# A change to a kernel

A Trainium2 kernel in raw Bass. Each change is traced through the code before it is run; then its result is given, and at the end why.

## The inputs

From the reference program:

~~~python
D_MODEL = 2048
BATCH = 1
SEQ = 256
DEPTH = 2
HEAD_DIM = 128
D_MIX = D_MODEL
N_HEADS_A = 10
N_HEADS_B = 6
N_HEADS_C = 8
N_HEADS_D = 8
IDX_HEADS = 16
IDX_DIM = 64
TOPK_MAX = 256
DILATED = ((128, 1), (512, 4), (2048, 16))
BLOCK = 128
ROPE_THETA = 10000.0
EPS = 1e-6
A_Q = N_HEADS_A * HEAD_DIM
IDX_Q = IDX_HEADS * IDX_DIM
B_W = N_HEADS_B * HEAD_DIM
C_W = N_HEADS_C * HEAD_DIM
D_W = N_HEADS_D * HEAD_DIM
SPLIT0 = (A_Q, HEAD_DIM, HEAD_DIM, IDX_Q, IDX_DIM, IDX_HEADS, B_W, B_W, B_W, D_MIX)
SPLIT1 = (C_W, C_W, C_W, D_W, D_W, D_W, N_HEADS_D, D_MIX)
IN0 = sum(SPLIT0)
IN1 = sum(SPLIT1)
F32 = jnp.float32
DEPTH_2 = 1
GDN_HEADS = 8
GDN_HEAD_DIM = 128
GDN_WIDTH = GDN_HEADS * GDN_HEAD_DIM
GDN_CONV = 4
GDN_CHUNK = 64
RWKV_HEAD_DIM = 64
RWKV_HEADS = 16
RWKV_WIDTH = RWKV_HEADS * RWKV_HEAD_DIM
RWKV_DECAY_LORA = 96
RWKV_ICLR_LORA = 96
RWKV_SHIFT_COLS = 3 * RWKV_WIDTH + RWKV_DECAY_LORA + RWKV_ICLR_LORA
RWKV_LN_EPS = 64e-5
S5_GROUP = 16
S5_WIDTH = 1024
def setup_inputs(seed=0):
    out = dict(first_inputs(seed))
    for name, value in second_inputs(seed + 1).items():
        if name != "x":
            out[name + "_2"] = value
    return out
def setup_inputs(seed=0):
    import zlib
    import numpy as np
    out = dict(_drawn_inputs(seed))
    spreads = {}
    factors = {}
    for name, (base, spread) in spreads.items():
        noise = np.random.default_rng([zlib.crc32(name.encode()), seed]).standard_normal(out[name].shape)
        drawn = base * np.exp(spread * noise) if base else spread * noise
        out[name] = __import__('jax').numpy.asarray(drawn.astype(out[name].dtype))
    for name, factor in factors.items():
        out[name] = (out[name] * factor).astype(out[name].dtype)
    return out
~~~

## The kernel

This version passes the check below. Parts that the changes do not touch are left out, as marked.

~~~python
from contextlib import ExitStack
import numpy as np
import concourse.bass as bass
from concourse import mybir
F32 = mybir.dt.float32
F32R = mybir.dt.float32r
ALU = mybir.AluOpType
ACT = mybir.ActivationFunctionType
AX_X = mybir.AxisListType.X
P = 128
SEQ = 256
MT = SEQ // P
# ... lines 13 to 22 left out
    def sb(self, name, shape, dt=F32):
        return self.stack.enter_context(self.nc.sbuf_tensor(f"{self.name}_{name}", shape, dt))
    def ps(self, name, shape):
        bank = self.stack.enter_context(self.nc.psum_tensor(f"{self.name}_{name}", [P, 512], F32))
# ... lines 27 to 41 left out
        self.eng, self.sem, self.last = eng, sem, 0
# ... lines 43 to 49 left out
def bcast_rows(ap, n=P):
    return ap.rearrange("(a w) -> a w", a=1).broadcast_to([n, ap.shape[0]])
def gemm(nc, ph, W, out, residual=None):
# ... lines 53 to 85 left out
    def load(sp):
        def one(cur, prev):
            if cur is None:
                return
            s, n, c0, w = cur
            for q in range(Q):
                sp.wait_ge(lo_done[q], n * 2 + (s + 1))
                sp.dma_start(raw[:, s * Q + q, :, 0:w], Wv[:, q * KQ:(q + 1) * KQ, bass.ds(c0, w)]).then_inc(raw_full[s * Q + q], 16)
        walk(sp, one)
    def products(pe):
        def one(cur, prev):
            if cur is None:
                return
            s, n, c0, w = cur
# ... lines 100 to 110 left out
        for q in range(Q):
            pe.sem_inc(used[q], 1)
        walk(pe, one)
    def scalar(act):
        def one(cur, prev):
            if cur is not None:
                s, n, c0, w = cur
                for q in range(Q):
                    act.wait_ge(raw_full[s * Q + q], (n + 1) * 16)
                    act.wait_ge(used[q], n * 2 + (s + 1))
                    nc.scalar.copy(hi[:, q, :, 0:w], raw[:, s * Q + q, :, 0:w]).then_inc(hi_done[q], 1)
            if prev is not None:
                s, n, c0, w = prev
                if residual is None:
                    act.wait_ge(used[Q - 1], n * 2 + (s + 2))
                    act.wait_ge(stored[s], (n + 1) * 16)
                    nc.scalar.copy(stage[:, s, 0, 0:w], acc[s][0][:, 0:w]).then_inc(act_staged[s], 1)
                    act.wait_ge(act_staged[s], n + 2)
                act.wait_ge(dve_staged[s], n + 2)
                act.dma_start(outv[:, :, bass.ds(c0, w)], stage[:, s, :, 0:w]).then_inc(stored[s], 16)
        for s in range(2):
            act.sem_inc(stored[s], 16)
            act.sem_inc(act_staged[s], 1)
# ... lines 134 to 136 left out
    def vector(dve):
        def one(cur, prev):
            if cur is not None:
                s, n, c0, w = cur
# ... lines 141 to 144 left out
            if prev is not None:
                s, n, c0, w = prev
# ... lines 147 to 157 left out
    def start(dve):
        for q in range(Q):
            dve.sem_inc(lo_done[q], 2)
        for s in range(2):
            dve.sem_inc(dve_staged[s], 1)
    return dict(load=load, products=products, scalar=scalar, vector=vector, start=start, aT=(aT_hi, aT_lo), stage=stage)
class Steps:
    def __init__(self, eng, sem):
        self.eng, self.own, self.count = eng, sem, {}
    def link(self, ins):
        self.tell(ins, self.own)
    def tell(self, ins, sem, wait=True):
        n = self.count.get(id(sem), 0) + 1
        self.count[id(sem)] = n
        ins.then_inc(sem, 1)
        if wait:
            self.eng.wait_ge(sem, n)
class Turner:
    def __init__(self, nc, ph, ident, name="turn"):
        self.nc, self.ident = nc, ident
        self.bank = [ph.ps(f"{name}{b}", [P, 4, P]) for b in range(2)]
# ... lines 179 to 194 left out
    def copy(self, eng, jobs):
        for srcs, dst, ready in jobs:
            eng.wait_ge(self.turned, self.n_copy + 1)
            rows, cols = srcs[0].shape[0], srcs[0].free_size()
            src = self.bank[self.n_copy % 2][0:cols, 0:len(srcs), 0:rows]
            if eng is self.nc.scalar:
                self.nc.scalar.copy(dst, src).then_inc(self.copied, 1)
            else:
                self.nc.vector.tensor_copy(dst, src).then_inc(self.copied, 1)
            self.n_copy += 1
    def copy_hi(self, act, jobs):
        for j, (srcs, (hi, lo), ready) in enumerate(jobs):
            act.wait_ge(self.turned, j + 1)
            self.nc.scalar.copy(hi, self.bank[j % 2]).then_inc(self.hi_copied, 1)
# ... lines 209 to 214 left out
class SoftmaxHeads:
    def __init__(self, nc, ph, ident, units):
        self.nc, self.ident, self.units = nc, ident, units
# ... lines 218 to 269 left out
    def scalar(self, act):
        nc, U = self.nc, self.units
        for u in range(len(U) + 2):
# ... lines 273 to 283 left out
            if 0 <= v < len(U):
# ... lines 285 to 288 left out
                nc.scalar.copy(self.pT[:, v % 2, 0:n, :], self.pT_ps[v % 2][:, 0:n, :]).then_inc(self.pT_copied, 1)
# ... lines 290 to 298 left out
                nc.vector.scalar_tensor_tensor(self.lg[:, u % 2, 0:ns], self.lg_ps[u % 2][:, 0:ns], x["scale"],
                                               x["mask"], x.get("op", ALU.mult), ALU.add).then_inc(self.lg_masked, 1)
# ... lines 301 to 322 left out
def norm_project(nc, name, C, x, g, W, out):
    with Phase(nc, name) as ph:
# ... lines 325 to 328 left out
        ident = ph.sb("ident", [P, P])
        x_in, squares, root, mean, scaled, recip = (ph.sem(s) for s in (
            "x_in", "squares", "root", "mean", "scaled", "recip"))
        turner = Turner(nc, ph, ident)
# ... lines 333 to 335 left out
        with nc.Block() as block:
            @block.sync
            def _(sp):
                sp.dma_start(xt[:, :, :], x.rearrange("(m p) d -> p m d", p=P)).then_inc(x_in, 16)
                sp.dma_start(gt[:, :], bcast_rows(g)).then_inc(x_in, 16)
                sp.dma_start(ident[:, :], C["ident"]).then_inc(x_in, 16)
# ... lines 342 to 349 left out
            def _(act):
# ... lines 351 to 357 left out
                nc.scalar.activation(ss[:, :], rs[:, :], ACT.Sqrt).then_inc(root, 1)
# ... lines 359 to 361 left out
            def _(dve):
# ... lines 363 to 365 left out
                dve.wait_ge(root, 1)
# ... lines 367 to 373 left out
def gated_project(nc, name, C, a, gate, W, x, out):
    K, N = W.shape
    with Phase(nc, name) as ph:
        at = ph.sb("at", [P, MT, K])
        gt = ph.sb("gt", [P, MT, D])
        ident = ph.sb("ident", [P, P])
        x_in, silu, gated, res_in = (ph.sem(s) for s in ("x_in", "silu", "gated", "res_in"))
        turner = Turner(nc, ph, ident)
# ... lines 382 to 384 left out
        with nc.Block() as block:
            @block.sync
            def _(sp):
# ... lines 388 to 390 left out
                sp.dma_start(ident[:, :], C["ident"]).then_inc(x_in, 16)
# ... lines 392 to 403 left out
            def _(act):
                if gate is not None:
                    act.wait_ge(x_in, 16 * loads)
                    for m in range(MT):
                        nc.scalar.activation(gt[:, m, :], gt[:, m, :], ACT.Silu).then_inc(silu, 1)
# ... lines 409 to 411 left out
            def _(dve):
                mm["start"](dve)
                dve.wait_ge(x_in, 16 * loads)
                for m in range(MT):
                    if gate is None:
                        dve.sem_inc(gated, 1)
                    else:
                        dve.wait_ge(silu, m + 1)
# ... lines 420 to 422 left out
HD = 128
N_A, N_B, N_I, DI = 10, 6, 16, 64
# ... lines 425 to 435 left out
def even_mix(nc, name, C, proj, y):
    SC = float(HD) ** -0.5
    with Phase(nc, name) as ph:
# ... lines 439 to 446 left out
        ident = ph.sb("ident", [P, P])
# ... lines 448 to 461 left out
        x_in, const_in, roped, dots_full, dots_relu, added, chosen, own_v, stored = (ph.sem(s) for s in (
            "x_in", "const_in", "roped", "dots_full", "dots_relu", "added", "chosen", "own_v", "stored"))
        turner = Turner(nc, ph, ident)
        prv = proj.rearrange("(m p) n -> p m n", p=P)
        def heads(m, c0, n, w=HD):
# ... lines 467 to 497 left out
        with nc.Block() as block:
            @block.sync
            def _(sp):
                for m in range(MT):
                    sp.dma_start(pr[:, m, :], prv[:, m, 0:EVEN_MIX]).then_inc(x_in, 16)
                for t, c in ((cos, "cos"), (sin, "sin"), (cosi, "cosi"), (sini, "sini"), (causal, "causal"),
                             (band, "band"), (count, "count")):
                    sp.dma_start(t[:, :, :], C[c].rearrange("(m p) n -> p m n", p=P)).then_inc(const_in, 16)
                sp.dma_start(ident[:, :], C["ident"]).then_inc(const_in, 16)
# ... lines 507 to 510 left out
            def _(pe):
                pe.wait_ge(const_in, 128)
# ... lines 513 to 525 left out
            def _(act):
                turner.copy(act, jobs)
                for n, (m, h) in enumerate(dots):
# ... lines 529 to 532 left out
                    nc.scalar.activation(relu[:, n % 4, 0:ns], soft.lg_ps[n % 2][:, 0:ns], ACT.Relu,
                                         scale=float(DI) ** -0.5).then_inc(dots_relu, 1)
                soft.scalar(act)
            @block.vector
            def _(dve):
# ... lines 538 to 540 left out
                dve.wait_ge(const_in, 128)
# ... lines 542 to 578 left out
                dve.sem_inc(chosen, 1)
                soft.vector(dve)
N_C, N_D = 8, 8
# ... lines 582 to 585 left out
def odd_mix(nc, name, C, proj, b_f, y):
# ... lines 587 to 589 left out
    with Phase(nc, name) as ph:
# ... lines 591 to 593 left out
        before = ph.sb("before", [P, P])
        upto = ph.sb("upto", [P, P])
        after = ph.sb("after", [P, P])
        ones = ph.sb("ones", [P, P])
        pick = ph.sb("pick", [N_D, N_D, P])
        ident = ph.sb("ident", [P, P])
# ... lines 600 to 610 left out
        (x_in, const_in, ready, pre, abs_, exp_, cum_full, cum_done, z_full, z_out, l_abs, l_exp, l_ln, l_done,
         r_full, w_arg, w_exp, w_done, oc_full, oc_done, own_v, stored, scaled, z_copied) = (ph.sem(s) for s in (
# ... lines 613 to 615 left out
        turner = Turner(nc, ph, ident)
# ... lines 617 to 633 left out
        with nc.Block() as block:
            @block.sync
            def _(sp):
                for m in range(MT):
                    sp.dma_start(pr[:, m, :], proj.rearrange("(m p) n -> p m n", p=P)[:, m, 0:ODD_MIX]).then_inc(x_in, 16)
                sp.dma_start(bf[:, :], bcast_rows(b_f)).then_inc(const_in, 16)
                sp.dma_start(causal[:, :, :], C["causal"].rearrange("(m p) n -> p m n", p=P)).then_inc(const_in, 16)
                for t, c in ((before, "before"), (upto, "upto"), (after, "after"), (ones, "ones"), (ident, "ident")):
                    sp.dma_start(t[:, :], C[c]).then_inc(const_in, 16)
                sp.dma_start(pick[:, :, :], C["pick"].rearrange("a (b c) -> a b c", b=N_D)).then_inc(const_in, 16)
# ... lines 644 to 648 left out
            def _(pe):
                pe.wait_ge(const_in, 128)
# ... lines 651 to 655 left out
                nc.tensor.matmul(rb[0][:, 1, 0:N_D], upto[:, :], lf[:, 1, :], start=False, stop=True).then_inc(cum_full, 1)
# ... lines 657 to 696 left out
            def _(act):
# ... lines 698 to 702 left out
                A(e1[:, :, :], e1[:, :, :], ACT.Exp, scale=-1.0).then_inc(exp_, 1)
                act.wait_ge(exp_, 1)
                A(e1[:, :, :], e1[:, :, :], ACT.Ln, bias=1.0).then_inc(abs_, 1)
                for i in range(N_C + 1):
                    h = i
                    if h < N_C:
# ... lines 709 to 715 left out
                        A(ez[:, s, :], az[:, s, :], ACT.Exp, scale=-1.0).then_inc(l_exp, 1)
# ... lines 717 to 725 left out
            def _(dve):
# ... lines 727 to 729 left out
                dve.wait_ge(const_in, 128)
# ... lines 731 to 775 left out
G_H, G_W = 8, 1024
# ... lines 777 to 779 left out
O_GZ = 3 * G_W
# ... lines 781 to 787 left out
N_IN = O_GL + 3 * D
QUAD = 4
LEVELS = (2, 4, 8, 16, 32, 64)
class Inverter:
    def __init__(self, nc, ph, joins, banks):
        self.nc, self.joins = nc, joins
# ... lines 794 to 797 left out
    def tensor(self, pe, rnd, lT, m, mT, ident):
        nc, L, HW = self.nc, len(LEVELS), P // 2
        for l, b in enumerate(LEVELS):
# ... lines 801 to 811 left out
            for i in range(2):
# ... lines 813 to 816 left out
                for h in range(QUAD):
                    hc = slice(h * HW, (h + 1) * HW)
                    last = nc.tensor.matmul(self.yb[i][:, hc], mT[i][:, h * P:(h + 1) * P], self.x[:, i, hc], start=True, stop=True)
                last.then_inc(self.y_full, 1)
            for i in range(2):
                pe.wait_ge(self.y_done, step(i) + 1)
                for h in range(QUAD):
                    c = slice(h * P, (h + 1) * P)
                    last = nc.tensor.transpose(self.tb[i][:, c], m[i][:, c], ident)
                last.then_inc(self.t_full, 1)
    def vector(self, dve, rnd, m):
        V, L, HW = self.nc.vector, len(LEVELS), P // 2
        for l, b in enumerate(LEVELS):
            for i in range(2):
                dve.wait_ge(self.x_full, (rnd * L + l) * 2 + i + 1)
                j = self.joins[:, l, :].unsqueeze(1).broadcast_to([P, QUAD, HW])
# ... lines 833 to 839 left out
    def scalar(self, act, rnd, mT):
        for l in range(len(LEVELS)):
            for i in range(2):
                act.wait_ge(self.t_full, (rnd * len(LEVELS) + l) * 2 + i + 1)
                self.nc.scalar.copy(mT[i], self.tb[i]).then_inc(self.t_done, 1)
    def finished(self, eng, rnd):
        eng.wait_ge(self.t_done, 2 * len(LEVELS) * (rnd + 1))
def heads4(ap):
    return ap.rearrange("p (h s) -> p h s", h=QUAD)
def gdn(nc, name, C, proj, conv_w, a_log, dt_bias, norm_w, out):
# ... lines 850 to 857 stand in the diff
        ba = ph.sb("ba", [P, MT, 2 * H])
        par = ph.sb("par", [P, 2 * H])
        nw = ph.sb("nw", [P, HD])
        ss = ph.sb("ss", [P, 2 * MT, H])
        rt = ph.sb("rt", [P, 2 * MT, H])
# ... lines 863 to 869 left out
        ident = ph.sb("ident", [P, P])
        upto = ph.sb("upto", [P, P])
        ones = ph.sb("ones", [P, P])
        low = ph.sb("low", [P, P])
        upi = ph.sb("upi", [P, P])
        join1 = ph.sb("join1", [P, P])
        joins = ph.sb("joins", [P, len(LEVELS), P // 2])
        join1T = ph.sb("join1T", [P, P])
        pick = ph.sb("pick", [H, H, P])
# ... lines 879 to 884 left out
        LT = ph.sb("LT", [P, 2, Q4])
        AT = ph.sb("AT", [P, 2, Q4])
        M = ph.sb("M", [P, 2, Q4])
        MTt = ph.sb("MTt", [P, 2, Q4])
        S = ph.sb("S", [P, Q4])
# ... lines 890 to 954 stand in the diff
                own = Steps(act, s["own_a"])
                act.wait_ge(s["g_in"], 1)
                own.link(A(gt[:, :, :], g[:, :, :], ACT.Abs))
                own.link(A(gt[:, :, :], gt[:, :, :], ACT.Exp, scale=-1.0))
# ... lines 959 to 968 stand in the diff
                act.wait_ge(s["e_in"], 1)
                own.link(A(eg[:, :, :], gc[:, :, :], ACT.Exp))
                A(kd[:, :, :], kd[:, :, :], ACT.Exp).then_inc(s["e_a"], 1)
                turner.copy(act, jobs)
                for q in range(NQ):
# ... lines 974 to 977 left out
                        act.wait_ge(s["diff"], 2 * n + 2)
                        A(eu[:, m, :], eu[:, m, :], ACT.Exp).then_inc(s["decay"], 1)
                    inv.scalar(act, q, [MTt[:, m, :] for m in range(MT)])
                act.wait_ge(s["y_rt"], 1)
                A(rt[:, 0:MT, :], ss[:, 0:MT, :], ACT.Sqrt).then_inc(s["y_rt_a"], 1)
# ... lines 983 to 989 stand in the diff
                    last = T.matmul(bank[0][:, (MT + m) * H:(MT + m + 1) * H], ones[:, :], g[:, m, :], start=True, stop=True)
                last.then_inc(s["gc_full"], 1)
                pe.wait_ge(s["gc_done"], 1)
                for m in range(MT):
                    last = T.transpose(bank[1][0:H, m * P:(m + 1) * P], gc[:, m, :], ident[:, :])
# ... lines 995 to 998 left out
                for q in range(NQ):
                    for m in range(MT):
                        n = q * MT + m
                        c = slice(m * P, (m + 1) * P)
                        if n:
                            pe.wait_ge(s["diff"], 2 * n)
                        for h in range(QUAD):
                            last = T.matmul(bank[0][:, h * P:(h + 1) * P], pick[:, q * QUAD + h, :], gcT[:, m, :], start=True, stop=True)
# ... lines 1007 to 1015 left out
                        for h in range(QUAD):
                            k = kT[:, q * QUAD + h, c]
                            last = T.matmul(bank[1][:, h * P:(h + 1) * P], k, k, start=True, stop=True)
                        last.then_inc(s["kk_full"], 1)
                        for h in range(QUAD):
                            last = T.matmul(bank[2][:, h * P:(h + 1) * P], kT[:, q * QUAD + h, c], qT[:, q * QUAD + h, c], start=True, stop=True)
# ... lines 1022 to 1031 left out
                    for m in range(MT):
                        n = q * MT + m
                        c = slice(m * P, (m + 1) * P)
                        if m:
                            pe.wait_ge(s["s_done"], q + 1)
                            for h in range(QUAD):
                                last = T.matmul(bank[0][:, h * P:(h + 1) * P], kT[:, q * QUAD + h, c], S[:, h * P:(h + 1) * P], start=True, stop=True)
                            last.then_inc(s["ks_full"], 1)
                        pe.wait_ge(s["x_done"], n + 1)
                        for h in range(QUAD):
                            hc = slice(h * P, (h + 1) * P)
                            last = T.matmul(bank[1][:, hc], MTt[:, m, hc], X[:, hc], start=True, stop=True)
                        last.then_inc(s["vn_full"], 1)
                        pe.wait_ge(s["vn_done"], n + 1)
                        if m == 0:
                            for h in range(QUAD):
                                hc = slice(h * P, (h + 1) * P)
                                last = T.matmul(bank[2][:, hc], qkv[:, 1, m, (q * QUAD + h) * P:(q * QUAD + h + 1) * P], vn[:, hc], start=True, stop=True)
                            last.then_inc(s["s_full"], 1)
                        else:
                            for h in range(QUAD):
                                hc = slice(h * P, (h + 1) * P)
                                T.matmul(bank[3][:, hc], qT[:, q * QUAD + h, c], S[:, hc], start=True, stop=True)
                        for h in range(QUAD):
                            hc = slice(h * P, (h + 1) * P)
                            last = T.matmul(bank[4][:, hc], AT[:, m, hc], vn[:, hc], start=True, stop=True)
                        last.then_inc(s["o_full"], 1)
            @block.vector
            def _(dve):
# ... lines 1061 to 1071 stand in the diff
                st.link(V.tensor_scalar(beta[:, :, :], beta[:, :, :], 1.0, None, ALU.add))
                st.link(V.reciprocal(beta[:, :, :], beta[:, :, :]))
                dve.wait_ge(s["gc_full"], 1)
                st.tell(V.tensor_copy(gc[:, :, :], bank[0][:, 0:MT * H].rearrange("p (m h) -> p m h", m=MT)), s["gc_done"])
# ... lines 1076 to 1093 stand in the diff
                st.tell(V.tensor_scalar(ss[:, :, :], ss[:, :, :], 1e-6, None, ALU.add), s["ssum"])
                dve.wait_ge(s["root"], 1)
                st.link(V.reciprocal(rt[:, :, :], rt[:, :, :]))
                for m in range(MT):
                    r = rt[:, 2 * m, :]
                    st.link(V.tensor_scalar(r, r, float(HD) ** -0.5, None, ALU.mult))
                    for p in range(2):
                        c = qkv[:, p, m, :].rearrange("p (h d) -> p h d", h=H)
# ... lines 1102 to 1110 stand in the diff
                    hs = slice(q * QUAD, (q + 1) * QUAD)
                    for m in range(MT):
                        n = q * MT + m
                        col = gc[:, m, hs].unsqueeze(2).broadcast_to([P, QUAD, P])
                        lo, up, lm, am = heads4(el[:, m, :]), heads4(eu[:, m, :]), heads4(L[:, m, :]), heads4(AT[:, m, :])
                        bc = lambda t: t.unsqueeze(1).broadcast_to([P, QUAD, P])
# ... lines 1117 to 1120 left out
                        st.tell(V.tensor_tensor(lo, lo, bc(low[:, :]), ALU.add), s["diff"])
                        st.tell(V.tensor_tensor(up, up, bc(upi[:, :]), ALU.add), s["diff"])
# ... lines 1123 to 1132 left out
                        st.link(V.tensor_tensor(mm, lm, bc(join1[:, :]), ALU.mult))
# ... lines 1134 to 1136 left out
                        st.link(V.tensor_tensor(mt, lt, bc(join1T[:, :]), ALU.mult))
# ... lines 1138 to 1140 left out
                    for m in range(MT):
                        n = q * MT + m
                        hb = lambda t: t[:, m, hs].unsqueeze(2).broadcast_to([P, QUAD, HD])
                        v = heads4(qkv[:, 2, m, q * QUAD * HD:(q + 1) * QUAD * HD])
# ... lines 1145 to 1165 left out
                            st.tell(V.tensor_tensor(yy, x, heads4(bank[4]), ALU.add), s["o_done"])
                for m in range(MT):
                    st.link(V.tensor_tensor(tmp[:, :], y[:, m, :], y[:, m, :], ALU.mult))
                    st.link(V.tensor_reduce(ss[:, m, :], tmp[:, :].rearrange("p (h d) -> p h d", h=H), AX_X, ALU.add))
                st.tell(V.tensor_scalar(ss[:, 0:MT, :], ss[:, 0:MT, :], 1.0 / HD, EPS, ALU.mult, ALU.add), s["y_rt"])
# ... lines 1171 to 1176 stand in the diff
                    st.link(V.tensor_tensor(yv, yv, nw[:, :].unsqueeze(1).broadcast_to([P, H, HD]), ALU.mult))
                    st.link(V.tensor_tensor(y[:, m, :], y[:, m, :], z[:, m, :], ALU.mult))
                dve.sem_inc(s["y_ready"], 1)
def rwkv_prepare(nc, name, C, proj, mu, w0, w_up, a0, a_up, k_k, k_a, r_k, al, be, ka, rh, vv, bonus, carry):
    NF = R_FEAT
    W = R_W
    HB = [(0, 512), (512, 1024)]
    with Phase(nc, name) as ph:
# ... lines 1185 to 1189 left out
        ident = ph.sb("ident", [P, P])
# ... lines 1191 to 1206 left out
        names = ("x_in", "const_in", "zeroed", "mixed_r", "mixed", "tanh", "pre_full", "w_pre", "a_pre", "w_sig",
# ... lines 1208 to 1210 left out
        bank = [ph.ps(f"bank{i}", [P, 512]) for i in range(6)]
        turner = Turner(nc, ph, ident)
# ... lines 1213 to 1215 left out
        with nc.Block() as block:
            @block.sync
            def _(sp):
# ... lines 1219 to 1221 left out
                sp.dma_start(mub[:, :], bcast_rows(mu)).then_inc(s["x_in"], 16)
                for t, c in ((ident, "ident"), (mid_in, "mid_in"), (mid_ex, "mid_ex"), (half, "half")):
                    sp.dma_start(t[:, :], C[c]).then_inc(s["const_in"], 16)
                for i, w in enumerate((w0, a0, k_k, k_a, r_k)):
                    sp.dma_start(prm[:, i, :], bcast_rows(w)).then_inc(s["const_in"], 16)
                sp.dma_start(ups[:, 0, :], w_up).then_inc(s["const_in"], 16)
                sp.dma_start(ups[:, 1, :], a_up).then_inc(s["const_in"], 16)
# ... lines 1229 to 1238 left out
            def _(pool):
                G = nc.gpsimd
                st = Steps(pool, s["own_p"])
                G.memset(pv[0:1, 0, :], 0.0).then_inc(s["zeroed"], 1)
# ... lines 1243 to 1250 left out
            def _(act):
# ... lines 1252 to 1258 left out
                for m in range(MT):
# ... lines 1260 to 1264 left out
                    A(rt[:, :], ss[:, :], ACT.Sqrt).then_inc(s["root"], 1)
# ... lines 1266 to 1276 left out
            def _(pe):
                T = nc.tensor
                pe.wait_ge(s["const_in"], 16 * 11)
# ... lines 1280 to 1300 left out
            def _(dve):
                V = nc.vector
                st = Steps(dve, s["own_v"])
# ... lines 1304 to 1310 left out
                dve.wait_ge(s["const_in"], 16 * 11)
                byh = lambda t: t.rearrange("p (h d) -> p h d", h=R_H)
                each = lambda t: t.unsqueeze(2).broadcast_to([P, R_H, R_D])
                for m in range(MT):
# ... lines 1315 to 1331 left out
                    dve.wait_ge(s["root"], m + 1)
# ... lines 1333 to 1347 left out
def rwkv(nc, name, C, proj, al, be, ka, rh, vv, bonus, carry, lnx_w, lnx_b, out):
# ... lines 1349 to 1352 left out
    with Phase(nc, name) as ph:
        tok = {n: ph.sb(n, [P, MT, W]) for n in ("be", "ka", "vv")}
        src = ph.sb("src", [P, 2, W])
        tT = {n: ph.sb(n + "T", [P, W // P, SEQ]) for n in ("al", "be", "ka", "rh")}
# ... lines 1357 to 1360 left out
        ident = ph.sb("ident", [P, P])
# ... lines 1362 to 1364 left out
        join1 = ph.sb("join1", [P, P])
        joins = ph.sb("joins", [P, len(LEVELS), P // 2])
        join1T = ph.sb("join1T", [P, P])
# ... lines 1368 to 1383 left out
        bank = [ph.ps(f"bank{i}", [P, 512]) for i in range(6)]
        turner = Turner(nc, ph, ident)
# ... lines 1386 to 1393 left out
        CONSTS = ((ident, "ident"), (low1, "low1"), (up1, "before"), (upi1, "upto"), (join1, "join1"), (join1T, "join1T"))
        row = lambda e: slice(e * R_D, (e + 1) * R_D)
        with nc.Block() as block:
            @block.sync
            def _(sp):
                for t, c in CONSTS:
                    sp.dma_start(t[:, :], C[c]).then_inc(s["const_in"], 16)
                sp.dma_start(joins[:, :, :], C["joins"].rearrange("p (a b) -> p a b", b=P // 2)).then_inc(s["const_in"], 16)
# ... lines 1402 to 1405 left out
                sp.dma_start(z[:, :, :], proj.rearrange("(m p) n -> p m n", p=P)[:, :, O_RZ:O_RZ + W]).then_inc(s["x_in"], 16)
                sp.dma_start(lnw[:, 0, :], bcast_rows(lnx_w)).then_inc(s["x_in"], 16)
                sp.dma_start(lnw[:, 1, :], bcast_rows(lnx_b)).then_inc(s["x_in"], 16)
# ... lines 1409 to 1413 left out
                sp.wait_ge(s["y_ready"], 1)
# ... lines 1415 to 1417 left out
            def _(act):
# ... lines 1419 to 1421 left out
                A(z[:, :, :], z[:, :, :], ACT.Silu).then_inc(s["zs"], 1)
                for q in range(NQ):
                    inv.scalar(act, q, [MTt[:, m, :] for m in range(MT)])
                for m in range(MT):
                    act.wait_ge(s["var"], m + 1)
                    A(rt[:, :], sm[:, 1, :], ACT.Sqrt).then_inc(s["root"], 1)
            @block.tensor
            def _(pe):
                T = nc.tensor
                pe.wait_ge(s["const_in"], 112)
# ... lines 1432 to 1494 left out
            def _(dve):
                V = nc.vector
                st = Steps(dve, s["own_v"])
                dve.wait_ge(s["x_in"], 128)
                dve.wait_ge(s["const_in"], 112)
                bc = lambda t: t.unsqueeze(1).broadcast_to([P, QUAD, P])
                st.link(V.memset(Hs[:, :, :], 0.0))
                for q in range(NQ):
# ... lines 1503 to 1521 left out
                    for m in range(MT):
# ... lines 1523 to 1529 left out
                        if m == 0:
# ... lines 1531 to 1536 left out
                            dve.sem_inc(s["h_done"], 1)
                dve.wait_ge(s["zs"], 1)
                for m in range(MT):
# ... lines 1540 to 1548 left out
                    dve.wait_ge(s["root"], m + 1)
# ... lines 1550 to 1555 left out
                dve.sem_inc(s["y_ready"], 1)
# ... lines 1557 to 1561 left out
def s5_scan(nc, name, C, proj, a_re, a_im, log_dt, b_re, b_im, c_re, c_im, d, out):
# ... lines 1563 to 1565 left out
    with Phase(nc, name) as ph:
# ... lines 1567 to 1586 left out
        ident = ph.sb("ident", [P, P])
# ... lines 1588 to 1606 left out
        turner = Turner(nc, ph, ident)
# ... lines 1608 to 1627 left out
        with nc.Block() as block:
            @block.sync
            def _(sp):
# ... lines 1631 to 1633 left out
                sp.dma_start(ident[:, :], C["ident"]).then_inc(s["const_in"], 16)
                sp.dma_start(u[:, :, :], proj.rearrange("(m p) n -> p m n", p=P)[:, :, O_SU:O_SU + S_W]).then_inc(s["const_in"], 16)
                sp.dma_start(parity[:, :], C["parity"]).then_inc(s["x_in"], 16)
# ... lines 1637 to 1640 left out
                sp.dma_start(dd[:, :], bcast_rows(d)).then_inc(s["x_in"], 16)
# ... lines 1642 to 1646 left out
            def _(pe):
                T = nc.tensor
                pe.wait_ge(s["const_in"], 32)
# ... lines 1650 to 1675 left out
            def _(act):
# ... lines 1677 to 1686 left out
                for j in range(NJ):
# ... lines 1688 to 1691 left out
                    nc.scalar.copy(b[:, j % 2, :, :], bu[j % 2]).then_inc(s["b_ready"], 1)
# ... lines 1693 to 1696 left out
            def _(pool):
                G = nc.gpsimd
                st = Steps(pool, s["own_p"])
                for i, n in enumerate(levels):
                    pool.wait_ge(s["level"], i + 1)
                    double(pool, G, st, n, 1, tb[:, 0, :], tb[:, 1, :])
                    pool.sem_inc(s["table_p"], 1)
                pool.wait_ge(s["table_v"], len(levels))
                for i in range(NJ + 1):
                    j = i
                    if j < NJ:
# ... lines 1708 to 1710 left out
                        G.tensor_tensor(p2[:, j % 2, :, :], swap(b[:, j % 2, :, :]), tab[:, j, :, :], ALU.mult).then_inc(s["p2_done"], 1)
                    j = i - 1
                    if j >= 0:
# ... lines 1714 to 1716 left out
                        G.tensor_tensor(q2[:, j % 2, :, :], swap(r[:, j % 2, :, :]), tab[:, j, :, :], ALU.mult).then_inc(s["q2_done"], 1)
            @block.vector
            def _(dve):
                V = nc.vector
                st = Steps(dve, s["own_v"])
# ... lines 1722 to 1754 left out
                dve.sem_inc(s["prm_ready"], 1)
# ... lines 1756 to 1760 left out
                dve.sem_inc(s["bc_ready"], 1)
# ... lines 1762 to 1770 left out
                dve.sem_inc(s["bc_ready"], 1)
# ... lines 1772 to 1774 left out
                for i, n in enumerate(levels):
                    dve.sem_inc(s["level"], 1)
# ... lines 1777 to 1783 left out
                    dve.sem_inc(s["table_v"], 1)
# ... lines 1785 to 1808 left out
def s5_glu(nc, name, C, proj, yg, glu_w, glu_b, out):
    K = S_W
    KT = K // P
    with Phase(nc, name) as ph:
# ... lines 1813 to 1816 left out
        ident = ph.sb("ident", [P, P])
        yT = ph.sb("yT", [P, KT, SEQ])
        g = ph.sb("g", [P, MT, K])
        x_in, w_in, zs, full, biased, sig, own, done, stored = (ph.sem(x) for x in (
            "x_in", "w_in", "zs", "full", "biased", "sig", "own", "done", "stored"))
        bank = [[ph.ps(f"bank{m}{i}", [P, 512]) for i in range(2)] for m in range(MT)]
        turner = Turner(nc, ph, ident)
# ... lines 1824 to 1826 left out
        with nc.Block() as block:
            @block.sync
            def _(sp):
                sp.dma_start(yt[:, :, :], yg.rearrange("(m p) n -> p m n", p=P)).then_inc(x_in, 16)
                sp.dma_start(ident[:, :], C["ident"]).then_inc(x_in, 16)
                sp.dma_start(z[:, :, :], proj.rearrange("(m p) n -> p m n", p=P)[:, :, O_SZ:O_SZ + S_W]).then_inc(x_in, 16)
                sp.dma_start(gb[:, :], bcast_rows(glu_b)).then_inc(x_in, 16)
# ... lines 1834 to 1849 left out
            def _(act):
                act.wait_ge(x_in, 64)
                turner.copy(act, jobs)
                nc.scalar.activation(z[:, :, :], z[:, :, :], ACT.Silu).then_inc(zs, 1)
# ... lines 1854 to 1858 left out
            def _(dve):
# ... lines 1860 to 1862 left out
                dve.wait_ge(zs, 1)
# ... lines 1864 to 1876 left out
def merge(nc, name, C, proj, branches, w_branch, gate_b, out):
    NBR, K = 3, 1024
    KT, TN = K // P, 512
    with Phase(nc, name) as ph:
# ... lines 1881 to 1886 left out
        ident = ph.sb("ident", [P, P])
        const_in, x_in, own, stored = (ph.sem(x) for x in ("const_in", "x_in", "own", "stored"))
# ... lines 1889 to 1892 left out
        turner = Turner(nc, ph, ident)
# ... lines 1894 to 1897 left out
        with nc.Block() as block:
            @block.sync
            def _(sp):
                sp.dma_start(ident[:, :], C["ident"]).then_inc(const_in, 16)
# ... lines 1902 to 1910 left out
            def _(pool):
                for n in range(NBR):
                    pool.sem_inc(g_free[n], 1)
                with pool.Fori(0, D // TN) as c:
                    for n in range(NBR):
                        pool.wait_ge(g_free[n], c + 1)
                        pool.dma_start(gt[n][:, :, :], projv[:, :, bass.ds(c * TN + (O_GL + n * D), TN)]).then_inc(g_full[n], 16)
                        pool.dma_start(gb[n][:, :], bcast_rows(gate_b[n])[:, bass.ds(c * TN, TN)]).then_inc(g_full[n], 16)
            @block.tensor
            def _(pe):
                for n in range(NBR):
                    pe.sem_inc(w_free[n], 1)
                pe.wait_ge(const_in, 16)
                turner.turn(pe, jobs)
                turner.all_copied(pe, len(jobs))
                with pe.Fori(0, D // TN) as c:
                    for n in range(NBR):
# ... lines 1928 to 1935 left out
                        pe.sem_inc(w_free[n], 1)
            @block.scalar
            def _(act):
                turner.copy(act, jobs)
                act.sem_inc(stored, 16)
# ... lines 1941 to 1948 left out
            def _(dve):
                TT = nc.vector.tensor_tensor
                for n in range(NBR):
                    dve.sem_inc(acc_free[n], 1)
                with dve.Fori(0, D // TN) as c:
# ... lines 1954 to 1956 left out
                    for n in range(NBR):
# ... lines 1958 to 1966 left out
                        dve.sem_inc(acc_free[n], 1)
# ... lines 1968 to 1970 left out
                        dve.sem_inc(g_free[n], 1)
                    dve.sem_inc(merged, 1)
def norm(nc, name, x, g, out):
    with Phase(nc, name) as ph:
# ... lines 1975 to 1979 left out
        x_in, squares, mean, root, own, done, stored = (ph.sem(n) for n in ("x_in", "squares", "mean", "root", "own", "done", "stored"))
        with nc.Block() as block:
            @block.sync
            def _(sp):
                sp.dma_start(xt[:, :, :], x.rearrange("(m p) d -> p m d", p=P)).then_inc(x_in, 16)
                sp.dma_start(gt[:, :], bcast_rows(g)).then_inc(x_in, 16)
# ... lines 1986 to 1990 left out
            def _(act):
# ... lines 1992 to 1997 left out
                nc.scalar.activation(ss[:, :], rs[:, :], ACT.Sqrt).then_inc(root, 1)
            @block.vector
            def _(dve):
                dve.wait_ge(squares, MT)
                nc.vector.tensor_scalar(rs[:, :], ss[:, :], 1.0 / D, EPS, ALU.mult, ALU.add).then_inc(mean, 1)
                dve.wait_ge(root, 1)
# ... lines 2004 to 2008 left out
def program(nc, a, out):
# ... lines 2010 to 2027 left out
    proj = scratch("proj2", [SEQ, N_IN])
# ... lines 2029 to 2045 left out
def constants():
# ... lines 2047 to 2054 left out
    before = dist >= 0
# ... lines 2056 to 2065 left out
    joins = [((r[:, None] // b % 2 == 1) & (r[None, :] // b == r[:, None] // b - 1)).astype(f) for b in (1,) + LEVELS]
# ... lines 2067 to 2092 left out
~~~

## The check

Each version is built for the chip and then run in the instruction-level simulator with its race detector on. The run must end, and the outputs must be finite and agree with the reference within bounds. A version can fail by a data race, a semaphore race, a deadlock, NaN or inf, wrong values, a read of memory that it has not written, or a refusal by the build. The simulator fills memory that was never written with NaN and refuses most reads of bytes that still belong to an earlier tile.

## Change 1, to the kernel above

~~~diff
--- before.py
+++ after.py
@@ -850,8 +850,10 @@
     H, CH = G_H, MT
     NQ = H // QUAD
     with Phase(nc, name) as ph:
-        sh = ph.sb("sh", [P, 2, 4, G_W])
-        cw = ph.sb("cw", [P, 2, 4, G_W])
+        NCT = 3 * G_W // P
+        cwr = ph.sb("cwr", [4 * NCT, P])
+        cw = ph.sb("cw", [P, 4, NCT])
+        cv = ph.sb("cv", [P, 4, 2, SEQ])
         tmp = ph.sb("tmp", [P, G_W])
         qkv = ph.sb("qkv", [P, 3, MT, G_W])
         z = ph.sb("z", [P, MT, G_W])
@@ -890,65 +892,47 @@
         X = ph.sb("X", [P, Q4])
         vn = ph.sb("vn", [P, Q4])
         y = ph.sb("y", [P, MT, G_W])
-        names = ("tap_in", "x_in", "const_in", "pooled", "conv", "silu", "squared", "ssum", "root", "unit", "own_v",
+        names = ("tap_in", "q_in", "k_in", "v_in", "z_in", "x_in", "const_in", "conv", "silu", "squared", "ssum", "root", "unit", "own_v",
                  "own_a", "g_in", "g_a", "g_ready", "gc_full", "gc_done", "gcT_full", "gcT_done", "gb_full", "diff",
                  "decay", "kk_full", "kq_full", "l_done", "lT_full", "lT_done", "at_done", "ks_full", "x_done",
                  "vn_full", "vn_done", "o_full", "o_done", "s_full", "s_done", "y_rt", "y_rt_a", "stored", "e_in",
-                 "e_a", "tap_used", "zs", "y_ready")
+                 "e_a", "first_tap", "cw_full", "cw_done", "flip_full", "back_full", "back_done", "zs", "y_ready")
         s = {n: ph.sem(n) for n in names}
+        part_in = [s["q_in"], s["k_in"], s["v_in"]]
         bank = [ph.ps(f"bank{i}", [P, 512]) for i in range(6)]
         turner = Turner(nc, ph, ident)
         inv = Inverter(nc, ph, joins, bank)
-        parts = [(m, p) for m in range(MT) for p in range(3)]
+        NU = NCT // 2
+        IN_BANKS = 4
         jobs = []
         for m in range(MT):
             for src, dst in ((0, qT), (1, kT)):
                 for a in range(0, H, 4):
                     jobs.append(([qkv[:, src, m, (a + i) * P:(a + i + 1) * P] for i in range(4)],
                                  dst[:, a:a + 4, m * P:(m + 1) * P], (s["unit"], 1)))
-        CONSTS = ((ident, "ident"), (upto, "upto"), (ones, "ones"), (low, "low"), (upi, "upi"), (join1, "join1"), (join1T, "join1T"))
+        CONSTS = ((upto, "upto"), (ones, "ones"), (low, "low"), (upi, "upi"), (join1, "join1"), (join1T, "join1T"))
         with nc.Block() as block:
             @block.sync
             def _(sp):
                 sp.dma_start(ba[:, :, :], proj.rearrange("(m p) n -> p m n", p=P)[:, :, O_GB:O_GB + 2 * H]).then_inc(s["x_in"], 16)
                 sp.dma_start(par[:, 0:H], bcast_rows(a_log)).then_inc(s["x_in"], 16)
                 sp.dma_start(par[:, H:2 * H], bcast_rows(dt_bias)).then_inc(s["x_in"], 16)
-                sp.dma_start(nw[:, :], bcast_rows(norm_w)).then_inc(s["x_in"], 16)
-                sp.dma_start(z[:, :, :], proj.rearrange("(m p) n -> p m n", p=P)[:, :, O_GZ:O_GZ + G_W]).then_inc(s["x_in"], 16)
-                for t, c in CONSTS:
-                    sp.dma_start(t[:, :], C[c]).then_inc(s["const_in"], 16)
-                sp.dma_start(joins[:, :, :], C["joins"].rearrange("p (a b) -> p a b", b=P // 2)).then_inc(s["const_in"], 16)
-                sp.dma_start(pick[:, :, :], C["pick"].rearrange("a (b c) -> a b c", b=H)).then_inc(s["const_in"], 16)
-                sp.wait_ge(s["pooled"], 1)
-                for n, (m, p) in enumerate(parts):
-                    if n >= 2:
-                        sp.wait_ge(s["conv"], n - 1)
-                        sp.wait_ge(s["tap_used"], n - 1)
-                    c = slice(p * G_W, (p + 1) * G_W)
-                    for j in range(4):
-                        back = 3 - j
-                        skip = back if m == 0 else 0
-                        sp.dma_start(sh[skip:P, n % 2, j, :], proj[m * P + skip - back:(m + 1) * P - back, c]).then_inc(s["tap_in"], 16)
-                        sp.dma_start(cw[:, n % 2, j, :], bcast_rows(conv_w[j, c])).then_inc(s["tap_in"], 16)
-                    sp.wait_ge(s["tap_in"], 128 * (n + 1))
+                for p in range(3):
+                    sp.dma_start(qkv[:, p, :, :], proj.rearrange("(m p) n -> p m n", p=P)[:, :, p * G_W:(p + 1) * G_W]).then_inc(part_in[p], 16)
+                    if p == 0:
+                        sp.dma_start(ident[:, :], C["ident"]).then_inc(s["tap_in"], 16)
+                        sp.dma_start(cwr[:, :], conv_w.rearrange("j (c p) -> (j c) p", p=P)).then_inc(s["tap_in"], 16)
+                sp.dma_start(nw[:, :], bcast_rows(norm_w)).then_inc(s["z_in"], 16)
+                sp.dma_start(z[:, :, :], proj.rearrange("(m p) n -> p m n", p=P)[:, :, O_GZ:O_GZ + G_W]).then_inc(s["z_in"], 16)
                 sp.wait_ge(s["y_ready"], 1)
                 sp.dma_start(out.rearrange("(m p) n -> p m n", p=P), y[:, :, :]).then_inc(s["stored"], 16)
                 sp.wait_ge(s["stored"], 16)
             @block.gpsimd
             def _(pool):
-                G = nc.gpsimd
-                for j in range(3):
-                    for n in range(2):
-                        last = G.memset(sh[0:4, n, j, :], 0.0)
-                last.then_inc(s["pooled"], 1)
-                for n, (m, p) in enumerate(parts):
-                    pool.wait_ge(s["tap_in"], 128 * (n + 1))
-                    a, b = sh[:, n % 2, 0, :], sh[:, n % 2, 1, :]
-                    k = 3 * n + 1
-                    G.tensor_tensor(a, a, cw[:, n % 2, 0, :], ALU.mult).then_inc(s["pooled"], 1)
-                    G.tensor_tensor(b, b, cw[:, n % 2, 1, :], ALU.mult).then_inc(s["pooled"], 1)
-                    pool.wait_ge(s["pooled"], k + 2)
-                    G.tensor_tensor(b, a, b, ALU.add).then_inc(s["pooled"], 1)
+                for t, c in CONSTS:
+                    pool.dma_start(t[:, :], C[c]).then_inc(s["const_in"], 16)
+                pool.dma_start(joins[:, :, :], C["joins"].rearrange("p (a b) -> p a b", b=P // 2)).then_inc(s["const_in"], 16)
+                pool.dma_start(pick[:, :, :], C["pick"].rearrange("a (b c) -> a b c", b=H)).then_inc(s["const_in"], 16)
             @block.scalar
             def _(act):
                 A = nc.scalar.activation
@@ -959,10 +943,24 @@
                 own.link(A(par[:, 0:H], par[:, 0:H], ACT.Exp))
                 own.link(A(beta[:, :, :], ba[:, :, 0:H], ACT.Exp, scale=-1.0))
                 own.tell(A(gt[:, :, :], gt[:, :, :], ACT.Ln, bias=1.0), s["g_a"])
-                for n, (m, p) in enumerate(parts):
-                    act.wait_ge(s["conv"], n + 1)
-                    c = qkv[:, p, m, :]
-                    A(c, c, ACT.Silu).then_inc(s["silu"], 1)
+                act.wait_ge(s["cw_done"], 1)
+                for u in range(NU + 3):
+                    if u < NU:
+                        act.wait_ge(s["flip_full"], u + 1)
+                        if u >= 4:
+                            act.wait_ge(s["back_full"], u - 3)
+                        for c in range(2):
+                            A(cv[:, u % 4, c, :], bank[2 + u % IN_BANKS][:, c * SEQ:(c + 1) * SEQ], ACT.Copy,
+                              scale=cw[:, 3, 2 * u + c:2 * u + c + 1]).then_inc(s["first_tap"], 1)
+                    if 1 <= u < NU + 1:
+                        act.wait_ge(s["conv"], u)
+                        A(cv[:, (u - 1) % 4, :, :], cv[:, (u - 1) % 4, :, :], ACT.Silu).then_inc(s["silu"], 1)
+                    if u >= 3:
+                        v = u - 3
+                        act.wait_ge(s["back_full"], v + 1)
+                        p, c0 = v * 2 * P // G_W, v * 2 * P % G_W
+                        nc.scalar.copy(qkv[:, p, :, c0:c0 + 2 * P], turner.bank[v % 2][:, :, :].rearrange("p (m c) t -> p m (c t)", m=MT)).then_inc(s["back_done"], 1)
+                act.wait_ge(s["z_in"], 32)
                 A(z[:, :, :], z[:, :, :], ACT.Silu).then_inc(s["zs"], 1)
                 act.wait_ge(s["ssum"], 1)
                 A(rt[:, :, :], ss[:, :, :], ACT.Sqrt).then_inc(s["root"], 1)
@@ -983,7 +981,29 @@
             @block.tensor
             def _(pe):
                 T = nc.tensor
-                pe.wait_ge(s["const_in"], 144)
+                pe.wait_ge(s["tap_in"], 32)
+                T.transpose(bank[1][:, 0:4 * NCT], cwr[:, :], ident[0:4 * NCT, 0:4 * NCT]).then_inc(s["cw_full"], 1)
+                for u in range(NU + 2):
+                    if u < NU:
+                        pe.wait_ge(part_in[u * 2 * P // G_W], 16)
+                        if u >= IN_BANKS:
+                            pe.wait_ge(s["conv"], u - IN_BANKS + 1)
+                        for c in range(2):
+                            for m in range(MT):
+                                ch = (2 * u + c) * P
+                                last = T.transpose(bank[2 + u % IN_BANKS][:, c * SEQ + m * P:c * SEQ + (m + 1) * P],
+                                                   qkv[:, ch // G_W, m, ch % G_W:ch % G_W + P], ident[:, :])
+                        last.then_inc(s["flip_full"], 1)
+                    if u >= 2:
+                        v = u - 2
+                        pe.wait_ge(s["silu"], v + 1)
+                        if v >= 2:
+                            pe.wait_ge(s["back_done"], v - 1)
+                        for m in range(MT):
+                            for c in range(2):
+                                last = T.transpose(turner.bank[v % 2][:, m * 2 + c, :], cv[:, v % 4, c, m * P:(m + 1) * P], ident[:, :])
+                        last.then_inc(s["back_full"], 1)
+                pe.wait_ge(s["const_in"], 128)
                 pe.wait_ge(s["g_ready"], 1)
                 for m in range(MT):
                     T.matmul(bank[0][:, m * H:(m + 1) * H], upto[:, :], g[:, m, :], start=True, stop=True)
@@ -1061,11 +1081,23 @@
                 V = nc.vector
                 st = Steps(dve, s["own_v"])
                 W = G_W
-                dve.wait_ge(s["x_in"], 80)
-                dve.wait_ge(s["const_in"], 144)
+                dve.wait_ge(s["x_in"], 48)
                 dt = par[:, H:2 * H].unsqueeze(1).broadcast_to([P, MT, H])
                 ea = par[:, 0:H].unsqueeze(1).broadcast_to([P, MT, H])
                 st.tell(V.tensor_tensor(g[:, :, :], ba[:, :, H:2 * H], dt, ALU.add), s["g_in"])
+                dve.wait_ge(s["cw_full"], 1)
+                st.tell(V.tensor_copy(cw[:, :, :], bank[1][:, 0:4 * NCT].rearrange("p (j c) -> p j c", j=4)), s["cw_done"])
+                for u in range(NU):
+                    dve.wait_ge(s["first_tap"], 2 * u + 2)
+                    for back in range(1, 4):
+                        for c in range(2):
+                            o = cv[:, u % 4, c, back:SEQ]
+                            last = V.scalar_tensor_tensor(o, bank[2 + u % IN_BANKS][:, c * SEQ:(c + 1) * SEQ - back],
+                                                          cw[:, 3 - back, 2 * u + c:2 * u + c + 1], o, ALU.mult, ALU.add)
+                            if back == 3 and c == 1:
+                                st.tell(last, s["conv"], wait=False)
+                            elif c == 1:
+                                st.link(last)
                 dve.wait_ge(s["g_a"], 1)
                 st.link(V.scalar_tensor_tensor(g[:, :, :], g[:, :, :], 0.0, gt[:, :, :], ALU.max, ALU.add))
                 st.tell(V.scalar_tensor_tensor(g[:, :, :], g[:, :, :], -1.0, ea, ALU.mult, ALU.mult), s["g_ready"])
@@ -1076,18 +1108,9 @@
                 st.tell(V.tensor_tensor(kd[:, :, :], bank[0][:, MT * H:2 * MT * H].rearrange("p (m h) -> p m h", m=MT), gc[:, :, :], ALU.subtract), s["e_in"])
                 dve.wait_ge(s["gcT_full"], 1)
                 st.tell(V.tensor_copy(gcT[:, :, :], bank[1][0:H, 0:SEQ].rearrange("p (m t) -> p m t", m=MT)), s["gcT_done"])
-                for n, (m, p) in enumerate(parts):
-                    dve.wait_ge(s["tap_in"], 128 * (n + 1))
-                    b = n % 2
-                    V.tensor_tensor(tmp[:, :], sh[:, b, 2, :], cw[:, b, 2, :], ALU.mult)
-                    st.link(V.tensor_tensor(qkv[:, p, m, :], sh[:, b, 3, :], cw[:, b, 3, :], ALU.mult))
-                    st.link(V.tensor_tensor(tmp[:, :], tmp[:, :], qkv[:, p, m, :], ALU.add))
-                    dve.wait_ge(s["pooled"], 3 * n + 4)
-                    st.tell(V.tensor_tensor(qkv[:, p, m, :], tmp[:, :], sh[:, b, 1, :], ALU.add), s["conv"])
-                    dve.sem_inc(s["tap_used"], 1)
-                for m in range(MT):
-                    for p in range(2):
-                        dve.wait_ge(s["silu"], m * 3 + p + 1)
+                for p in range(2):
+                    dve.wait_ge(s["back_done"], NU // 3 * (p + 1))
+                    for m in range(MT):
                         c = qkv[:, p, m, :]
                         st.link(V.tensor_tensor(tmp[:, :], c, c, ALU.mult))
                         st.link(V.tensor_reduce(ss[:, 2 * m + p, :], tmp[:, :].rearrange("p (h d) -> p h d", h=H), AX_X, ALU.add))
@@ -1102,9 +1125,10 @@
                         last = V.tensor_tensor(c, c, rt[:, 2 * m + p, :].unsqueeze(2).broadcast_to([P, H, HD]), ALU.mult)
                         st.link(last)
                 dve.sem_inc(s["unit"], 1)
-                dve.wait_ge(s["silu"], 6)
+                dve.wait_ge(s["back_done"], NU)
                 turner.all_copied(dve, len(jobs))
                 dve.wait_ge(s["e_a"], 1)
+                dve.wait_ge(s["const_in"], 128)
                 c = qkv[:, 1, 0, :].rearrange("p (h d) -> p h d", h=H)
                 st.link(V.tensor_tensor(c, c, kd[:, 0, :].unsqueeze(2).broadcast_to([P, H, HD]), ALU.mult))
                 for q in range(NQ):
@@ -1171,6 +1195,7 @@
                 dve.wait_ge(s["y_rt_a"], 1)
                 st.link(V.reciprocal(rt[:, 0:MT, :], rt[:, 0:MT, :]))
                 dve.wait_ge(s["zs"], 1)
+                dve.wait_ge(s["z_in"], 32)
                 for m in range(MT):
                     yv = y[:, m, :].rearrange("p (h d) -> p h d", h=H)
                     st.link(V.tensor_tensor(yv, yv, rt[:, m, :].unsqueeze(2).broadcast_to([P, H, HD]), ALU.mult))
~~~

### Trace

1. Hunks in order.
 - Buffers: `sh` and the old `cw` (32 KiB per partition each) go. `cwr [96,128]`, `cw [128,4,24]` and `cv [128,4,2,256]` (8 KiB) come. `NCT` = 24.
 - Semaphores: `pooled` and `tap_used` go. `q_in`, `k_in`, `v_in`, `z_in`, `first_tap`, `cw_full`, `cw_done`, `flip_full`, `back_full`, `back_done` come. `NU` = 12, `IN_BANKS` = 4. `ident` leaves `CONSTS`.
 - sync: `qkv` is loaded directly, one DMA per part. `ident` and `cwr` count on `tap_in`, `nw` and `z` on `z_in`.
 - gpsimd: all arithmetic goes; eight constant DMAs count on `const_in`.
 - scalar: a 15-trip loop does the first tap, Silu and the copy back.
 - tensor: a transpose of the weights, then a 14-trip loop of flips into banks 2..5 and back transposes into `turner.bank`.
 - vector: a weight copy, then a 12-trip loop of three taps. Waits on `back_done`, `const_in` and `z_in` replace the old ones.

2. Space and counts. SBUF shrinks by about 55 KiB. PSUM is 6 banks plus the turner's 2, eight in all, as before. The names list has 52 semaphores plus those of the turner and inverter, below the 256 on the core, of which some are reserved.

3. DMA totals. `x_in`: `ba` and two `par` loads make 48, and DVE waits 48. `tap_in`: `ident` and `cwr` make 32, and PE waits 32. `z_in`: 32, waited by Act before the `z` Silu and by DVE before `nw`. `const_in`: `CONSTS` now has 6 entries, plus `joins` and `pick`, so 8*16 = 128; PE and DVE both wait 128. Each `part_in[p]` has one DMA and a wait of 16. Every wait is for the full total, so a partial count from two DMAs in flight cannot satisfy one. The DMA page of the Trainium skill says only the full count means all data landed, and these waits comply. Gpsimd-issued DMAs with equal dtypes are ordinary.

4. Weights. `conv_w.rearrange("j (c p) -> (j c) p")` gives row j*24+c, 96 rows of 128. `T.transpose(bank[1][:, 0:4 * NCT], cwr[:, :], ident[0:4 * NCT, 0:4 * NCT])` has 96 input partitions, a 96x96 identity and output [128,96]. DVE waits `cw_full` and copies it as `p j c`, so `cw[p,j,c]` is tap j of channel c*128+p. DVE waits on `cw_done` through `tell`, and Act through `act.wait_ge(s["cw_done"], 1)`. Bank 1 is next written after `gc_done`, which DVE raises later than that copy.

5. Flips on PE. u = 0..3 wait `part_in[0]`, 4..7 part 1, 8..11 part 2. For u=3, c=1, `ch` = 896, so the slice ends at 1024, in range. Four [128,128] outputs fill columns 0..511 of bank 2+u%4: one bank, with c*256 + token contiguous across m. Each output has its own columns and nothing accumulates, so clearing of written bits does no harm. Is the bank free at u=4? PE waits `conv` >= 1, which DVE raises on its last read of unit 0; Act's reads of unit 0 precede, because DVE waited `first_tap` >= 2. At u=11 the wait is `conv` >= 8, unit 7, also bank 5. Act and DVE never read the same bank at once, since DVE starts unit u only at `first_tap` 2u+2, both of Act's reads.

6. Taps. The first tap writes all 256 tokens with `cw[:, 3, ...]`. For back=1..3, `cv[back:256] += x[0:256-back] * cw[3-back]`. The old code paired tap j with a shift of 3-j and zeros before the start, so the arithmetic agrees, including across the m boundary.
 The vector op has one PSUM tensor, one SBUF tensor and an SBUF [128,1] fp32 scalar, which the PSUM page of the Trainium skill permits (at most one tensor input from PSUM). The first tap is a Copy with a per-partition scale, PSUM to SBUF; ScalarE reads PSUM and takes pointer scales.

7. DVE neighbours. Back=1, c=0 has no increment; back=1, c=1 has `st.link`. Does back=2, c=0 read stale `cv`? The link wait is on a later DVE instruction, and that queue is strict FIFO, with no next op starting until the pipe has emptied. Both c values are therefore finished before back=2. The same holds between 2 and 3. Back=3, c=0 is covered by `conv` on c=1. `wait=False` is safe: the next unit uses another `cv` slot, and DVE comes back to this one only four units later, behind a `first_tap` that Act raises after its own wait for this unit's `conv`.

8. `cv` slots. Act at u=4 rewrites slot 0 after `act.wait_ge(s["back_full"], 1)`: PE's back transpose of unit 0 has read it. At u=11 it waits for 8, unit 7, slot 3. Silu of unit u-1 waits `conv` >= u, so DVE is done. PE waits `silu` v+1 before the back transpose.

9. `turner.bank` slots within the loop. PE for v=2 waits `back_done` >= 1, unit 0's copy; v=11 waits 10, unit 9, same bank 1. Act's copy of v waits `back_full` v+1. Index m*2+c with `"p (m c) t -> p m (c t)"` gives [128,2,256], matching `qkv[:, p, :, c0:c0+256]`; v=11 gives p=2, c0=768. These columns of `qkv` were flipped by PE before unit v reached `back_full`, so nothing still needs the raw values. Other units touch other columns.

10. Deadlock. Act trip 0 needs flip 0, which needs only DMAs and the weight transpose; `cw_done` needs DVE after `g_in`, which Act takes earlier. A middle trip, Act u=6: `flip_full` 7 (PE trip 6, needing `conv` 3 and the back transposes through unit 3), `back_full` 3 (unit 2), `conv` 6, then `back_full` 4 (unit 3, PE trip 5, needing `silu` 4 from Act trip 4 and `back_done` 2 from Act trip 4). All point backward. PE trip 6 after its flip needs `silu` 5, Act trip 5. Last, PE trip 13: `silu` 12 from Act trip 12 and `back_done` 10 from Act trip 12. Act trip 14 needs `back_full` 12. No cycle.

11. After the loop. PE waits `const_in` and `g_ready`. DVE reaches `g_ready` after its loop and `g_a`, which Act raised before its loop. DVE then gets `gc_full`, `gcT_full` and `back_done` 4 and 8, which are whole parts q and k. Act meanwhile does `z` and waits `ssum`, which DVE gives. Banks 2..5 are reused only after PE's `g_ready` wait, hence after `conv` of unit 11.

12. Does the real turner overwrite `turner.bank` while Act still copies units 10 and 11? PE leaves its loop with only `back_done` 10 known, and DVE raises `unit` having waited only for 8. But the jobs carry `(s["unit"], 1)`, and `unit` follows `dve.wait_ge(s["root"], 1)`. Act's `root` Sqrt stands after all its copies in its FIFO, so they have finished. The body of `turn` is left out; the `ready` entry is the one it was given before. The q and k squares read only finished parts. The v part is read by DVE after `back_done` 12.

13. Constants on other engines. `low`, `upi`, `join1` and `joins` are first used by DVE inside the q loop, after the added `const_in` wait. `pick`, `upto` and `ones` are used by PE after its own wait. `ident` is covered by `tap_in`.

14. Weighing. No fault remains. The riskiest access is the reuse of `turner.bank` after the new loop, closed by `dve.wait_ge(s["root"], 1)` before `unit`. Next is the pointer scale on Copy, where a builder restriction would show as a refusal. The forecast is that the version passes.

Verdict before the run: it passes the check (chance of passing: 87 in 100).

### Result

The version passed the check.

## Why change 1 passed

A near version failed with a semaphore race:

~~~text
SemaphoreRace: SP (I-6697) increments semaphore 102:gdn_x_in from 48 to 64 and is not ordered after DVE (I-7641)'s wait for it >= 48, which can be met by SP (I-6689) (incremented it to 16), SP (I-6690) (incremented it to 32), SP (I-6691) (incremented it to 48) and also by SP (I-6690) (incremented it to 32), SP (I-6691) (incremented it to 48) and this update: on hardware the wait may pass after either.
~~~

From that version to this one:

~~~diff
--- before.py
+++ after.py
@@ -893,5 +893,5 @@
         vn = ph.sb("vn", [P, Q4])
         y = ph.sb("y", [P, MT, G_W])
-        names = ("tap_in", "qkv_in", "x_in", "const_in", "conv", "silu", "squared", "ssum", "root", "unit", "own_v",
+        names = ("tap_in", "q_in", "k_in", "v_in", "z_in", "x_in", "const_in", "conv", "silu", "squared", "ssum", "root", "unit", "own_v",
                  "own_a", "g_in", "g_a", "g_ready", "gc_full", "gc_done", "gcT_full", "gcT_done", "gb_full", "diff",
                  "decay", "kk_full", "kq_full", "l_done", "lT_full", "lT_done", "at_done", "ks_full", "x_done",
@@ -899,4 +899,5 @@
                  "e_a", "first_tap", "cw_full", "cw_done", "flip_full", "back_full", "back_done", "zs", "y_ready")
         s = {n: ph.sem(n) for n in names}
+        part_in = [s["q_in"], s["k_in"], s["v_in"]]
         bank = [ph.ps(f"bank{i}", [P, 512]) for i in range(6)]
         turner = Turner(nc, ph, ident)
@@ -918,10 +919,10 @@
                 sp.dma_start(par[:, H:2 * H], bcast_rows(dt_bias)).then_inc(s["x_in"], 16)
                 for p in range(3):
-                    sp.dma_start(qkv[:, p, :, :], proj.rearrange("(m p) n -> p m n", p=P)[:, :, p * G_W:(p + 1) * G_W]).then_inc(s["qkv_in"], 16)
+                    sp.dma_start(qkv[:, p, :, :], proj.rearrange("(m p) n -> p m n", p=P)[:, :, p * G_W:(p + 1) * G_W]).then_inc(part_in[p], 16)
                     if p == 0:
                         sp.dma_start(ident[:, :], C["ident"]).then_inc(s["tap_in"], 16)
                         sp.dma_start(cwr[:, :], conv_w.rearrange("j (c p) -> (j c) p", p=P)).then_inc(s["tap_in"], 16)
-                sp.dma_start(nw[:, :], bcast_rows(norm_w)).then_inc(s["x_in"], 16)
-                sp.dma_start(z[:, :, :], proj.rearrange("(m p) n -> p m n", p=P)[:, :, O_GZ:O_GZ + G_W]).then_inc(s["x_in"], 16)
+                sp.dma_start(nw[:, :], bcast_rows(norm_w)).then_inc(s["z_in"], 16)
+                sp.dma_start(z[:, :, :], proj.rearrange("(m p) n -> p m n", p=P)[:, :, O_GZ:O_GZ + G_W]).then_inc(s["z_in"], 16)
                 sp.wait_ge(s["y_ready"], 1)
                 sp.dma_start(out.rearrange("(m p) n -> p m n", p=P), y[:, :, :]).then_inc(s["stored"], 16)
@@ -960,5 +961,5 @@
                         p, c0 = v * 2 * P // G_W, v * 2 * P % G_W
                         nc.scalar.copy(qkv[:, p, :, c0:c0 + 2 * P], turner.bank[v % 2][:, :, :].rearrange("p (m c) t -> p m (c t)", m=MT)).then_inc(s["back_done"], 1)
-                act.wait_ge(s["x_in"], 80)
+                act.wait_ge(s["z_in"], 32)
                 A(z[:, :, :], z[:, :, :], ACT.Silu).then_inc(s["zs"], 1)
                 act.wait_ge(s["ssum"], 1)
@@ -985,5 +986,5 @@
                 for u in range(NU + 2):
                     if u < NU:
-                        pe.wait_ge(s["qkv_in"], 16 * (u * 2 * P // G_W + 1))
+                        pe.wait_ge(part_in[u * 2 * P // G_W], 16)
                         if u >= IN_BANKS:
                             pe.wait_ge(s["conv"], u - IN_BANKS + 1)
@@ -1195,5 +1196,5 @@
                 st.link(V.reciprocal(rt[:, 0:MT, :], rt[:, 0:MT, :]))
                 dve.wait_ge(s["zs"], 1)
-                dve.wait_ge(s["x_in"], 80)
+                dve.wait_ge(s["z_in"], 32)
                 for m in range(MT):
                     yv = y[:, m, :].rearrange("p (h d) -> p h d", h=H)
~~~

The place most easily broken is DVE's early `dve.wait_ge(s["x_in"], 48)`, which guards `ba` and `par` while sync goes on issuing loads. It holds because `x_in` now has exactly three DMAs, 3*16 = 48; `nw` and `z` count on `z_in`, waited for at 32.

In the near version both counted on `x_in`, with later waits of 80. The message has I-6697 raise `x_in` from 48 to 64; by issue order that is likely the `nw` load. The wait for 48 could be met by the `ba` and `par` loads, or by part of them together with `nw`, so it did not prove that those three had landed. The lines moving `nw` and `z` to `s["z_in"]`, and the Act and DVE waits following them, remove this.

The near version's `qkv_in` has the same shape: three DMAs and PE waits for 16, 32 and 48. `part_in[p]` gives each DMA its own semaphore. That part was not named; its outcome alone was not run.

The deciding rule comes from the message, and the DMA page of the Trainium skill agrees: when DMAs in flight share a semaphore, a later one's early engine increments can fill an earlier count. It reports stale data from this on trn2, so a fault of this kind is real on a chip.

The trace in hindsight. The forecast was right. Step 3 decided it: the totals 48, 32, 32, 128 and 16 per part each equal their wait, which is what the near version lacked on `x_in`.

Step 7 is false in "no next op starting until the pipe has emptied": the VectorE page says an op that is not held starts earlier, and that DRAIN is no visibility fence. What covers back=1, c=0 is the intervening c=1 op and the `st.link` wait on it.

Step 12 leans on the left-out body of `turn`. The pass settles, for the build and the simulator, the doubt in step 14 about a pointer scale on Copy.

To carry over. When loads are split or shared among DMA semaphores, check that each wait equals the total of all DMAs that may be in flight on that semaphore; a wait for a partial total needs its own semaphore, unless each increment it does not count is ordered after the wait or after the increments it counts.
